# A change to a kernel

A Trainium2 kernel in raw Bass. Each change is traced through the code before it is run; then its result is given, and at the end why.

## The inputs

From the reference program:

~~~python
D_MODEL = 1024
BATCH = 1
SEQ = 256
DEPTH = 2
GRID_W = 64
CTX_LEN = 256
EPS = 1e-6
ROPE_THETA = 10000.0
NEG = -1e30
HEAD_DIM = 64
BLOCK = 128
WINDOW = 128
FOURIER_DIM = D_MODEL // 2
FOURIER_GROUPS = 4
FOURIER_GROUP_DIM = FOURIER_DIM // FOURIER_GROUPS
WIN_HEADS = (D_MODEL // 2) // HEAD_DIM
WIN_KV_HEADS = WIN_HEADS // 4
MIX_IN_DIM = FOURIER_DIM + (WIN_HEADS + 2 * WIN_KV_HEADS) * HEAD_DIM
DIFF_HEADS = D_MODEL // (2 * HEAD_DIM)
FFN_DIM = 2816
N_EXPERTS = 8
TOP_K = 2
EXPERT_DIM = 7 * D_MODEL // 2
kernel_name = "hybrid_fourier_window_diffattn_moe_dit"
_drawn_inputs = setup_inputs
def setup_inputs(seed: int = 0) -> dict:
    key = jax.random.key(seed)
    ks = jax.random.split(key, 20)
    n_even = (DEPTH + 1) // 2
    n_odd = DEPTH // 2
    f32 = jnp.float32
    def w(k, shape, fan_in, gain=1.0):
        return jax.random.normal(k, shape, f32) * (gain * fan_in ** -0.5)
    return {
        "x": jax.random.normal(ks[0], (BATCH, SEQ, D_MODEL), f32),
        "c": jax.random.normal(ks[1], (BATCH, D_MODEL), f32),
        "ctx": jax.random.normal(ks[2], (BATCH, CTX_LEN, D_MODEL), f32),
        "c_ctx": jax.random.normal(ks[3], (D_MODEL,), f32),
        "ada_w": w(ks[4], (DEPTH, D_MODEL, 6 * D_MODEL), D_MODEL, 0.5),
        "ada_b": 0.01 * jax.random.normal(ks[5], (DEPTH, 6 * D_MODEL), f32),
        "norm_g": 1.0 + 0.01 * jax.random.normal(ks[6], (DEPTH, 4, D_MODEL), f32),
        "mix_in_w": w(ks[7], (n_even, D_MODEL, MIX_IN_DIM), D_MODEL),
        "mix_out_w": w(ks[8], (n_even, D_MODEL, D_MODEL), D_MODEL),
        "win_sink": 0.5 * jax.random.normal(ks[9], (n_even, WIN_HEADS), f32),
        "diff_qkv_w": w(ks[10], (n_odd, D_MODEL, 3 * D_MODEL), D_MODEL),
        "diff_out_w": w(ks[11], (n_odd, D_MODEL, D_MODEL), D_MODEL),
        "diff_lambda": 0.1 * jax.random.normal(ks[12], (n_odd, 4, HEAD_DIM), f32),
        "diff_subln_g": 1.0 + 0.01 * jax.random.normal(ks[13], (n_odd, 2 * HEAD_DIM), f32),
        "ffn_in_w": w(ks[14], (n_even, D_MODEL, 2 * FFN_DIM), D_MODEL),
        "ffn_out_w": w(ks[15], (n_even, FFN_DIM, D_MODEL), FFN_DIM),
        "router_w": w(ks[16], (n_odd, D_MODEL, N_EXPERTS), D_MODEL),
        "expert_in_w": w(ks[17], (n_odd, N_EXPERTS, D_MODEL, 2 * EXPERT_DIM), D_MODEL),
        "expert_out_w": w(ks[18], (n_odd, N_EXPERTS, EXPERT_DIM, D_MODEL), EXPERT_DIM),
    }
def setup_inputs(seed=0):
    import zlib
    import numpy as np
    out = dict(_drawn_inputs(seed))
    spreads = {}
    factors = {'norm_g': 3.357, 'win_sink': 64.0, 'diff_subln_g': 26.904}
    for name, (base, spread) in spreads.items():
        noise = np.random.default_rng([zlib.crc32(name.encode()), seed]).standard_normal(out[name].shape)
        drawn = base * np.exp(spread * noise) if base else spread * noise
        out[name] = __import__('jax').numpy.asarray(drawn.astype(out[name].dtype))
    for name, factor in factors.items():
        out[name] = (out[name] * factor).astype(out[name].dtype)
    return out
~~~

## The kernel

This version passes the check below. Parts that the changes do not touch are left out, as marked.

~~~python
from contextlib import ExitStack
import math
import numpy as np
import concourse.bass as bass
from concourse import mybir
F32 = mybir.dt.float32
F32R = mybir.dt.float32r
I32 = mybir.dt.int32
BF16 = mybir.dt.bfloat16
ACT = mybir.ActivationFunctionType
ALU = mybir.AluOpType
AX_X = mybir.AxisListType.X
P = 128
D = 1024
DK = D // P
SEQ = 256
TILES = 4
XT = 2
# ... lines 19 to 23 left out
NE = 8
ED = 3584
CAP = 96
GROUP = 32
# ... lines 28 to 31 left out
SCALE = HD ** -0.5
LAM_INIT = 0.8 - 0.6 * math.exp(-0.3)
RAW = 6
SPL = 3
BLK = 2048
# ... lines 37 to 47 left out
BANKS = {CAP: (512,) * 5 + (128,), SMALL: (512,) * 3 + (256,)}
def upto(cap, bank):
    return {CAP: (1, 2, 3, 4, 5, 6), SMALL: (1, 2, 3, 6, 6, 6)}[cap][bank]
def pass_upto(cap, bank):
    return {CAP: (1, 2, 3, 4, 5), SMALL: (1, 2, 5)}[cap][bank]
TURN_ORDER = {CAP: (4, 5, 0, 1, 2, 3), SMALL: (0, 1, 2, 3)}
def turned_upto(cap, bank):
    return {CAP: {4: 1, 0: 2, 1: 3, 2: 4, 3: 5}, SMALL: {0: 1, 1: 2, 2: 3, 3: 5}}[cap][bank]
def kept_upto(cap, bank):
# ... lines 57 to 72 stand in the diff
def first_fetches():
    place = {b: s for s, b in enumerate([b for b in USES if b[0] != "O"][:IN_SLOTS] +
                                        [b for b in USES if b[0] == "O"][:OUT_SLOTS])}
    free = {s: USE_AT[b] for b, s in place.items()}
    fills, count, fetches = {b: 1 for b in place}, [1] * (IN_SLOTS + OUT_SLOTS), []
    for b in USES:
        if b in place:
            continue
        fits = [s for s in free if s < IN_SLOTS or b[0] == "O"]
# ... lines 82 to 90 left out
def capacity(rnd, e):
    return SMALL if rnd == 0 and e in SMALL_PLACES else CAP
# ... lines 93 to 100 left out
def sums_at(i, place):
# ... lines 102 to 105 left out
    at = 2 * (i - 6) + place - 1
# ... lines 107 to 112 left out
T_ID, T_TRI, T_ROPE, T_DFT = 0, 128, 384, 576
T_MOE = T_DFT + 1280
T_ALL = T_MOE + 128 * 3 + 16
def constant_tables():
# ... lines 117 to 122 left out
    for tile in range(XT):
        tok = tile * P + r
        for axis, pos in enumerate((tok // 64, tok % 64)):
            ang = (pos[:, None].astype(np.float32) * inv[None, :]).astype(np.float64)
            at = T_ROPE + tile * 32 + axis * 16
# ... lines 128 to 144 left out
def backbone(nc, x, c, ctx_in, c_ctx, ada_w, ada_b, norm_g, mix_in_w, mix_out_w, win_sink, diff_qkv_w,
# ... lines 146 to 150 left out
    RES = sb("residual", [P, TILES, D])
    ID = sb("ident", [P, P])
    CST = sb("cond_stationary", [P, DK, 32])
# ... lines 154 to 162 left out
    RSTD = sb("rstd", [P, 16])
# ... lines 164 to 168 left out
    SUMS = sb("row_sums", [P, 4])
# ... lines 170 to 172 left out
    GSUB = sb("subln_col", [P, 2])
# ... lines 174 to 176 left out
    ORD = sb("order", [1, NE], I32)
# ... lines 178 to 188 left out
    PA = sb("pos_assign", [P, NE + 1, 2, XT])
    CUR = sb("cur_pa", [P, 2, XT])
    def area(*specs):
        with ExitStack() as s:
            return [s.enter_context(nc.sbuf_tensor(n, sh, dt)) for n, sh, dt in specs]
    R0 = RAW * BLK
    W0 = 2 * SPL * BLK + 8192
    WRAW, WHI, WLO, HT, WORK, MODB, T2 = area(
        ("w_raw", [P, RAW, BLK], F32), ("w_hi", [P, SPL, BLK], F32R), ("w_lo", [P, SPL, BLK], F32R),
        ("h_t", [P, 2, DK, 512], F32R), ("work", [P, 12288], F32), ("mod_buf", [P, 1536], F32), ("tables", [P, 512], F32))
    _, ASP = area(("pad_a", [P, R0 + W0 + 12288], F32), ("act_split", [P, 2, 2, 512], F32R))
# ... lines 200 to 217 stand in the diff
        n = int(np.prod(dims))
        v = WORK[:, off:off + n]
        if len(dims) == 1:
            return v
        names = "abcd"[:len(dims)]
        return v.rearrange(f"p ({' '.join(names)}) -> p {' '.join(names)}",
                           **{k: d for k, d in zip(names[1:], dims[1:])})
    F_N = work(0, TILES, 512)
    V0 = work(2048, TILES, P)
# ... lines 227 to 243 left out
    OA = work(10240, XT, D)
    ROT1 = MODB[:, 0:512]
    XN = {0: work(5120, TILES, D), 1: work(0, TILES, D), 2: work(4096, TILES, D)}
    TF = {0: work(0, 2, 512), 1: work(4096, 2, 512), 2: work(8192, 2, 512)}
    JUNK0 = work(1024, D)
    POST = {0: (work(5120, 2, D), work(7168, D), (work(8192, D), work(10240, D)), work(9216, D)),
            1: (work(0, 2, D), work(2048, D), (work(11264, D), work(10240, D)), work(3072, D)),
            2: (POST2[:, 0:1, :], POST2[:, 1, :], POST2[:, 2, :], POST2[:, 3, :]),
# ... lines 252 to 258 stand in the diff
    SINKU = SINK.rearrange("p (k j) -> p j k", k=2)
    TRI, ROPE = T2[:, 0:256], T2[:, 256:448]
    UPPER, ONES, IOTA, IOTA8 = TM[:, 0:P], TM[:, P:2 * P], TM[:, 2 * P:3 * P], TM[:, 3 * P:3 * P + 16]
    mod = nc.dram_tensor("mod_scratch", [2, 2, 6 * D], F32, kind="Internal").ap()
    ps = stack.enter_context(nc.psum_tensor("ps", [P, 8, 512], F32))
    PSF = ps.rearrange("p b n -> p (b n)")
    def sem(name):
        return stack.enter_context(nc.semaphore(name))
# ... lines 267 to 270 left out
    w_landed = [sem(f"w_landed{i}") for i in range(IN_SLOTS + OUT_SLOTS)]
# ... lines 272 to 347 left out
    v_even = sem("v_even")
    v_odd = sem("v_odd")
    lam_dve = sem("lam_dve")
    lam_exp = sem("lam_exp")
# ... lines 352 to 358 stand in the diff
    router_cols = sem("router_cols")
    bias_rdy = sem("bias_rdy")
    parts_rdy = sem("parts_rdy")
    parts_evac = sem("parts_evac")
    x_scaled = sem("x_scaled")
    counts_rdy = sem("counts_rdy")
    logits_rdy = sem("logits_rdy")
# ... lines 366 to 379 left out
    tr_bank = sem("tr_bank")
    actt_bank = sem("actt_bank")
    ptt_ready = sem("ptt_ready")
    pt_done = sem("pt_done")
    gate_done = sem("gate_done")
    y_hi = sem("y_hi")
    y_lo = sem("y_lo")
    comb_rdy = sem("comb_rdy")
    acc_done = sem("acc_done")
# ... lines 389 to 427 left out
    for n, (kind, i) in enumerate(raw_order):
        s = n % RAW
        total[s] += 16 * (len(blocks[i]) if kind == "w" else 1)
        if kind == "w":
            slot_w[i], land_w[i] = s, total[s]
        else:
            slot_a[i], land_a[i] = s, total[s]
# ... lines 435 to 440 stand in the diff
                return work(4096, ED)
            return work(0, ED) if s == KEEP else WMOE[:, at:at + ED]
        return (work(7680, BLK), WMOE[:, 22528:24576], XW[:])[s - IN_SLOTS]
    LATER_SLOTS = (0, 1, 2, 3)
    def nth(kind, i):
        return i + {"G": 0, "U": DK, "O": 2 * DK}[kind]
# ... lines 447 to 470 left out
    UNIT_BANK = {0: ((0, 1, 2, 3), (4, 5, 6, 7)), 1: ((0, 1, 2, 3), (4, 5, 6, 7)), 2: ((0, 1, 2, 3), (2, 3, 6, 7))}
    block = stack.enter_context(nc.Block())
    @block.sync
    def _(sp):
        sp.dma_start(MROW[0:8, 0, :], c[0].rearrange("(k p) -> k p", p=P)).then_inc(crow_in, 16)
        sp.dma_start(MROW[8:16, 0, :], c_ctx.rearrange("(k p) -> k p", p=P)).then_inc(crow_in, 16)
        sp.dma_start(ID[:], tables[:, T_ID:T_ID + P]).then_inc(crow_in, 16)
        for t in range(XT):
            sp.dma_start(RES[:, t, :], x[0, t * P:(t + 1) * P, :]).then_inc(x_in, 16)
        for n, (kind, i) in enumerate(raw_order):
            if n >= RAW:
                was, j = raw_order[n - RAW]
                if was == "w":
                    sp.wait_ge(lo_done, j + 1)
                elif j < PE_ADA:
                    sp.wait_ge(ada_used, j + 1)
                else:
                    sp.wait_ge(ada_added, j - PE_ADA + 1)
            slot = n % RAW
            if kind == "ada":
                sp.dma_start(WRAW[:, slot, :], ada_block(i)).then_inc(landed[slot], 16)
                continue
            for src, dims, p0, pn in blocks[i]:
                sp.dma_start(slot_view(slot, dims, p0, pn), src).then_inc(landed[slot], 16)
            if i == 0:
                for t in range(XT):
                    sp.dma_start(RES[:, XT + t, :], ctx_in[0, t * P:(t + 1) * P, :]).then_inc(ctx_in_sem, 16)
            if i == 2:
                sp.dma_start(T2[:, 0:448], tables[:, T_TRI:T_TRI + 448]).then_inc(tab_in, 16)
                sp.dma_start(DFT, tables[:, T_DFT:T_DFT + 1280]).then_inc(tab_in, 16)
                sp.dma_start(SINK[:], win_sink.broadcast_to([P, 8])).then_inc(tab_in, 16)
                sp.dma_start(GSUB[:, 0:1], diff_subln_g.rearrange("a p -> p a")).then_inc(small_in, 16)
                sp.dma_start(RW[:], router_w[0].rearrange("(k p) e -> p k e", p=P)).then_inc(small_in, 16)
        def fetch(rnd, kind, e, i, order=None):
            done = w_landed[moe_slot(rnd, kind, e, i)]
            w = moe_view(rnd, kind, e, i)
            place = order[e] if order else e
            if kind == "O":
                rows = expert_out_w[0, place, 256 * i:256 * i + 256, :]
                sp.dma_start(w, rows.rearrange("(p j) n -> p j n", j=2)).then_inc(done, 16)
            else:
                c0 = 0 if kind == "G" else ED
                sp.dma_start(w, expert_in_w[0, place, i * P:(i + 1) * P, c0:c0 + ED]).then_inc(done, 16)
        def experts(rnd):
            if rnd == 0:
                sp.wait_ge(lo_done, B_MOE - 4)
                fetch(0, "G", 0, 0)
                sp.wait_ge(lo_done, B_MOE - 2)
                fetch(0, "G", 0, 1)
                sp.wait_ge(scores, U0 + U1)
                fetch(0, "G", 0, 2)
                fetch(0, "O", 0, 0)
                sp.wait_ge(pv_done, U0 + U1)
                fetch(0, "G", 0, 4)
                sp.wait_ge(lo_done, B_MOE)
                fetch(0, "G", 0, 3)
                sp.wait_ge(used, B_MOE)
# ... lines 528 to 535 stand in the diff
                        sp.wait_ge(order_rdy, 1)
                        order += [sp.value_load(ORD[0:1, j:j + 1], min_val=0, max_val=NE - 1) for j in RANK_AT[1:]]
                    sp.wait_ge(used, B_MOE + after)
                    fetch(0, kind, e, i, order)
                return
            sp.wait_ge(used, moe_base(rnd))
            with sp.Fori(0, NE) as e:
                for kind in ("G", "U"):
                    for i in range(DK):
                        n = nth(kind, i)
                        sp.wait_ge(used, moe_base(rnd) + e * EB +
                                   (n - LATER_IN + 1 if n >= LATER_IN else 2 * DK - LATER_IN + n + 1 - EB))
                        fetch(rnd, kind, e, i)
                for i in range(ED // 256):
                    n = nth("O", i)
                    sp.wait_ge(used, moe_base(rnd) + e * EB +
# ... lines 552 to 554 left out
        sp.wait_ge(flag_rdy, 1)
        more = sp.value_load(CNT[0:1, 0:1], min_val=0, max_val=1)
        with sp.If(more > 0):
            for rnd in range(1, ROUNDS):
                experts(rnd)
            sp.wait_ge(over_rdy, XT)
        sp.end_ifs()
        for t in range(XT):
            sp.wait_ge(fin_rdy, t + 1)
            sp.dma_start(out[0, t * P:(t + 1) * P, :], POST[3][2][t]).then_inc(out_done, 16)
        sp.wait_ge(out_done, 16 * XT)
    @block.gpsimd
    def _(pool):
        def bias(g):
            for c_ in range(4):
                at = 2048 * (g % 3) + 512 * c_
                src = ada_b[g // 3:g // 3 + 1, at:at + 512].broadcast_to([2, 512])
                pool.dma_start(MT[32 * c_:32 * c_ + 2, g % 2, :], src).then_inc(bias_in[g % 2], 16)
        def store(g):
            pool.wait_ge(ada_out, g + 1)
            for c_ in range(4):
                at = 2048 * (g % 3) + 512 * c_
                pool.dma_start(mod[g // 3, :, at:at + 512],
                               MT[32 * c_:32 * c_ + 2, g % 2, :]).then_inc(mod_stored[g], 16)
# ... lines 579 to 589 left out
        def gate_rows(p):
            layer, piece, gi = [(0, 2, 1), (0, 5, 3), (1, 2, 1)][p]
            gb, ngb = POST[p][0], POST[p][1]
            for st in range(gb.shape[1]):
                src = mod[layer, st:st + 1, piece * D:(piece + 1) * D]
                pool.dma_start(gb[:, st, :], src.broadcast_to([P, D])).then_inc(gate_in, 16)
            pool.dma_start(ngb, norm_g[layer, gi:gi + 1, :].broadcast_to([P, D])).then_inc(gate_in, 16)
# ... lines 597 to 620 left out
        pool.dma_start(T2[:, 0:256], lam_row.broadcast_to([P, 256])).then_inc(lam_in, 16)
# ... lines 622 to 629 left out
    def _(act):
        at = [0]
        def hi_upto(n):
            for b in range(at[0], min(n, B_MOE)):
# ... lines 634 to 636 left out
                act.activation(WHI[:, b % SPL, :], WRAW[:, slot_w[b], :], ACT.Copy).then_inc(hi_done, 1)
            at[0] = max(at[0], n)
        squared = [0]
        def sqrt(c0, n, count=D, of=None):
            act.wait_ge(*(of or (sq_done, squared[0])))
            act.activation(STD[:, c0:c0 + n], SS[:, c0:c0 + n], ACT.Sqrt, bias=EPSC[:],
                           scale=1.0 / count).then_inc(std_ready, 1)
# ... lines 644 to 648 left out
        def norm_hi(s, st, ahead=None):
            for u in range(4):
# ... lines 651 to 654 left out
                act.activation(HT[:, 0, 2 * u:2 * u + 2, 256 * st:256 * st + 256],
                               TF[s][:, n % 2, :].rearrange("p (k t) -> p k t", k=2), ACT.Copy).then_inc(ht_hi, 1)
# ... lines 657 to 661 left out
        def xn(s, event_n, tiles):
            act.wait_ge(rstd_ready, event_n)
            for t in tiles:
                act.activation(XN[s][:, t, :], RES[:, t, :], ACT.Copy, scale=RSTD[:, 4 + t:5 + t]).then_inc(xn_ready, 1)
# ... lines 666 to 689 left out
        def act_hi_part(k):
# ... lines 691 to 695 left out
            act.activation(act_split(0, k), ACTF[:, k, :], ACT.Copy).then_inc(hidden_hi, 1)
# ... lines 697 to 700 left out
        act.activation(CST[:, :, 0:2], ps[:, 7, 0:16].rearrange("p (s k) -> p k s", s=2),
                       ACT.Copy).then_inc(cond_rdy, 1)
# ... lines 703 to 708 left out
        for h in range(2):
            act.activation(WHI[:, 0, 1024 * h:1024 * h + 1024], WRAW[:, slot_w[0], 1024 * h:1024 * h + 1024],
                           ACT.Copy).then_inc(hi_half if h == 0 else hi_done, 1)
        at[0] = 1
# ... lines 713 to 727 left out
        act.activation(F_N, ps[:, 0:4, :], ACT.Copy).then_inc(f_copied, 1)
# ... lines 729 to 737 left out
        act.activation(V0[:, 2:4, :], ps[:, 2:4, P:2 * P], ACT.Copy).then_inc(kv_ctx, 1)
        for n in range(9):
            if n < 8:
# ... lines 741 to 743 left out
                act.activation(AT0[:, n % 2, :], ps[:, 4 + n % 2, :], ACT.Copy).then_inc(at_ready, 1)
            if n >= 1:
                u = n - 1
                act.wait_ge(dft2, u + 1)
                act.activation(HT[:, 0, u % 4, 256 * (u // 4):256 * (u // 4) + 256], ps[:, Z_BANK[u % 2], 0:256],
                               ACT.Copy).then_inc(z_hi, 1)
        act.wait_ge(qk_tr, 1)
        act.activation(KT0, ps[:, 0, :], ACT.Copy).then_inc(qk_evac, 1)
        for j in range(4):
            act.wait_ge(qk_tr, j + 2)
            act.activation(QT0[:, j, :], ps[:, (j + 1) % 4, :], ACT.Copy).then_inc(qk_evac, 1)
        def exps0(u):
# ... lines 756 to 759 left out
            for kv in range(2):
                act.activation(PR0[:, p + kv, 0:nk], ps[:, p + kv, 0:nk], ACT.Exp, bias=NEGM[:, p + kv:p + kv + 1],
                               scale=SCALE, accum_out=SUMS[:, p + kv:p + kv + 1])
            act.activation(ES[:, p:p + 2], TS[:, p:p + 2], ACT.Exp).then_inc(exps, 1)
        def output0(u):
            t, j = u // 4, u % 4
            act.wait_ge(pv_done, u + 1)
            act.activation(HT[:, 0, 4 + j, t * P:t * P + P], ps[:, 6, 0:P], ACT.Copy).then_inc(z_hi, 1)
        exps0(0)
        exps0(1)
        for u in range(U0):
            nc_ = 4 if u < 8 else 2
            for kv in range(2):
# ... lines 773 to 775 left out
                act.activation(PTU[:, u % 2, kv, 0:nc_, :],
                               ps[:, 4 + kv, 0:nc_ * P].rearrange("p (c q) -> p c q", c=nc_),
                               ACT.Copy).then_inc(pt_even if kv == 0 else pt_odd, 1)
# ... lines 779 to 805 left out
        def nat_evac_q(n):
            act.wait_ge(nat_tr, n + 1)
            if n < 2:
                act.activation(QT1[:, 4 * n:4 * n + 4, :],
                               ps[:, 4 * n:4 * n + 2, :].rearrange("p b (j t) -> p (b j) t", j=2),
                               ACT.Copy).then_inc(nat_evac, 1)
            else:
                k0, b0, b2 = 4 * (n - 2), QKV_BANK[n][0], QKV_BANK[n][2]
                act.activation(KT1[:, k0:k0 + 2, :], ps[:, b0:b0 + 2, :], ACT.Copy)
                act.activation(KT1[:, k0 + 2:k0 + 4, :], ps[:, b2:b2 + 2, :], ACT.Copy).then_inc(nat_evac, 1)
        for n in range(6):
# ... lines 817 to 826 left out
            if n in (2, 3):
                act.wait_ge(nat_tr, n)
                b2 = QKV_BANK[n][2]
                act.activation(NAT[:, 2:4, :], ps[:, b2:b2 + 2, :], ACT.Copy).then_inc(nat_ctx, 1)
            if n >= 4:
                b0 = QKV_BANK[n][0]
                act.activation(V1[:, 0:2, 512 * (n - 4):512 * (n - 4) + 512], ps[:, b0:b0 + 2, :],
                               ACT.Copy).then_inc(v_even, 1)
# ... lines 835 to 851 left out
        def heads_hi(t):
            for b in range(2):
                act.wait_ge(o_tr, 2 * t + b + 1)
                act.activation(ZT[:, 0, 4 * b:4 * b + 4, P * t:P * t + P],
                               ps[:, HEAD_BANK[t] + b, :].rearrange("p (h q) -> p h q", h=4), ACT.Copy,
                               scale=GSUB[:, 1:2]).then_inc(z_hi, 1)
        exps1(0)
        exps1(1)
        for u in range(U1):
# ... lines 861 to 864 left out
            act.activation(PT2[:, p, :, :], ps[:, 4 + p, :].rearrange("p (c q) -> p c q", c=4),
                           ACT.Copy).then_inc(pt_even if p == 0 else pt_odd, 1)
# ... lines 867 to 881 left out
        def logit_parts(t):
            act.wait_ge(parts_rdy, t + 1)
            act.activation(PART[:, t, :], ps[:, 6, P * t:P * t + P], ACT.Copy).then_inc(parts_evac, 1)
# ... lines 885 to 888 left out
        for b in range(2):
            act.wait_ge(h_tr, b + 1)
            act.activation(HTF[:, 4 * b:4 * b + 4, 0:P], ps[:, 4 + b, :].rearrange("p (k t) -> p k t", k=4),
                           ACT.Copy).then_inc(h_evac, 1)
        logit_parts(0)
        for t in range(XT):
            act.wait_ge(post_done, 9 + t)
            square(RES[:, t, :], POST[2][3], 4 + t)
        sqrt(4, 2)
# ... lines 898 to 906 stand in the diff
            def hte(e, cap):
                g = NE * rnd + e
                for k in range(DK):
                    if k % 4 == 0:
                        act.wait_ge(gather_rdy, 2 * g + k // 4 + 1)
                    bank, at = gather_at(k)
                    act.activation(HTE[:, k, 0:cap], ps[:, bank, at * cap:(at + 1) * cap], ACT.Identity,
                                   bias=COL[:, k:k + 1], scale=ACOL[:, 0, k:k + 1]).then_inc(hte_ready, 1)
            def silu(e):
                g, cap = NE * rnd + e, capacity(rnd, e)
                for b, n in enumerate(BANKS[cap]):
                    if b + 1 < len(BANKS[cap]):
                        act.wait_ge(in_done, 10 * g + pass_upto(cap, b))
                    else:
# ... lines 921 to 940 stand in the diff
                    for p0, np_, bank, c0, nc_, q0, d0 in half:
                        ins = act.activation(YS[q0:q0 + np_, 0, d0:d0 + nc_], ps[p0:p0 + np_, bank, c0:c0 + nc_],
                                             ACT.Copy)
                    ins.then_inc(y_hi, 1)
            if rnd:
                with act.Fori(0, NE) as e:
                    hte(e, CAP)
                    silu(e)
                    transposed(e)
                    yhi(e)
                return
# ... lines 952 to 976 stand in the diff
                act.wait_ge(acc_done, 4 * NE * rounds - 1 + 2 * t)
                if t:
                    act.wait_ge(sq, 1)
                act.activation(POST[3][3], YACC[:, t, :], ACT.Square, accum_out=SS[:, 4 + t:5 + t]).then_inc(sq, 1)
            act.wait_ge(sq, XT)
            act.activation(STD[:, 4:4 + XT], SS[:, 4:4 + XT], ACT.Sqrt, bias=EPSC[:], scale=1.0 / D).then_inc(std, 1)
# ... lines 983 to 990 left out
    def _(pe):
        def mm(out_, l, r, first, last):
            return pe.matmul(out_, l, r, start=first, stop=last, skip_group_check=True)
# ... lines 994 to 1009 left out
        def norm_tr_stage(s, st):
# ... lines 1011 to 1016 left out
            for u in range(4):
                if st == 0 and u == 3 and s:
                    pe.wait_ge(cols_read, s + 1)
                bank = UNIT_BANK[s][st][u]
# ... lines 1021 to 1025 left out
        def linear(b, src, streams, banks, before=None, done=None, between=None):
# ... lines 1027 to 1080 left out
        for n in range(9):
# ... lines 1082 to 1090 left out
            if n >= 1:
# ... lines 1092 to 1099 left out
                mm(z, DFT[:, 1152:1280], AT0[:, u % 2, 256:512], False, True).then_inc(dft2, 1)
# ... lines 1101 to 1329 left out
        mm(ps[:, 7, 96:96 + NE], ONES, RBIAS[:, 0, :], True, True).then_inc(bias_rdy, 1)
# ... lines 1331 to 1335 left out
        fold(1).then_inc(logits_rdy, 1)
        pe.wait_ge(assign_rdy, 1)
        before, every = COUNT[:, 0, :], COUNT[:, 1, :]
        mm(ps[:, 5, 0:8], before, ASB[:, 0, :], True, True)
        mm(ps[:, 5, 8:16], before, ASB[:, 1, :], True, False)
# ... lines 1341 to 1347 stand in the diff
        def in_block(cap, k, w, hold, ended):
            first, last = k == 0, k == DK - 1
            for b, n in enumerate(BANKS[cap]):
                if first:
                    hold(b)
                for q in range(4):
                    if cap == SMALL:
                        tg, cols = q % 2, w[:, ED // 2 * (q // 2) + 512 * b:ED // 2 * (q // 2) + 512 * b + n]
                    elif b == 5:
                        tg, cols = 2, w[:, 3072 + 256 * (q // 2):3328 + 256 * (q // 2)].rearrange(
                            "p (d j) -> p j d", j=2)[:, q % 2, :]
                    elif q < 3:
                        tg, cols = q, w[:, 512 * b:512 * b + 512]
                    else:
                        tg, cols = b % 3, w[:, 2560 + 512 * (b // 3):3072 + 512 * (b // 3)]
                    ins = mm(ps[group(q), b, 0:n], HTE[:, k, group(tg)], cols, first, last)
# ... lines 1364 to 1366 left out
        def hidden(m, j, tg):
            c_, half = m // 2, m % 2
            if c_ < 5:
                tile, q = 4 * c_ + 2 * half + j, tg
# ... lines 1371 to 1382 stand in the diff
                last = m == 13 and j == 1
                for tg in range(3):
                    mm(ps[group(tg), 6, :], hidden(m, j, tg), w[:, j, 0:512], first, last)
                mm(ps[group(3), 6, :], hidden(m, j, 0), w[:, j, 512:1024], first, last)
                for n, (tg, c_) in enumerate(QUARTERS):
                    ins = mm(ps[group(n), 7, 0:256], hidden(m, j, tg),
                             w[:, j, 512 + 256 * c_:768 + 256 * c_], first, last)
            return ins
        def small_out_block(m, w):
            for j in range(2):
                first = m == 0 and j == 0
                last = m == 13 and j == 1
                for n in range(4):
                    c_, tg = n // 2, n % 2
# ... lines 1397 to 1399 left out
        def experts(rnd):
            def gather(e):
                g, cap = NE * rnd + e, capacity(rnd, e)
                pe.wait_ge(onehot_rdy, g + 1)
                if not isinstance(g, int) or g:
                    before = capacity(rnd, e - 1) if rnd == 0 else CAP
                    pe.wait_ge(pt_done, g)
                    pe.wait_ge(actt_bank, 6 * (g - 1) + (2 if before == CAP else 0))
# ... lines 1408 to 1421 stand in the diff
                g, cap = NE * rnd + e, capacity(rnd, e)
                def turn():
                    if not isinstance(g, int) or g:
                        pe.wait_ge(pt_done, g)
                    for t in range(XT):
                        ins = pe.transpose(ps[0:cap, 5, P * (t + 1):P * (t + 2)], ONEHOT[:, 0 if rnd else e % 2, t, 0:cap], ID[:])
                    ins.then_inc(ptt_ready, 1)
                banks = [b for b in TURN_ORDER[cap] if b < 5]
                for b in TURN_ORDER[cap]:
# ... lines 1431 to 1435 left out
                    if b < 5:
                        ins.then_inc(tr_bank, step(turned_upto, cap, banks, banks.index(b)))
# ... lines 1438 to 1442 left out
            def product(kind, e, i):
                g, cap = NE * rnd + e, capacity(rnd, e)
                if kind == "O":
                    if i == 0:
                        pe.wait_ge(actt_bank, 6 * g + 6)
                    return (out_block if cap == CAP else small_out_block)(i, weights(kind, e, i)).then_inc(used, 1)
                def hold(b):
                    if kind == "U":
                        pe.wait_ge(silu_bank, 6 * g + upto(cap, b))
                    elif b >= 4:
                        pe.wait_ge(hte_ready, DK * g + 4 * (b - 3))
                    elif not isinstance(g, int) or g:
                        pe.wait_ge(actt_bank, 6 * (g - 1) + kept_upto(capacity(rnd, e - 1) if rnd == 0 else CAP, b))
                def ended(b, ins):
                    ins.then_inc(in_done, pass_upto(cap, b) - (pass_upto(cap, b - 1) if b else 0))
                if kind == "G":
                    pe.wait_ge(hte_ready, DK * g + i + 1)
                in_block(cap, i, weights(kind, e, i), hold, ended).then_inc(used, 1)
            if rnd:
                with pe.Fori(0, NE) as e:
                    g = NE * rnd + e
                    pe.wait_ge(y_lo, 2 * g)
                    pe.wait_ge(acc_done, 4 * g + 1)
# ... lines 1466 to 1472 left out
                    pe.wait_ge(y_lo, 2 * g + 2)
                    pe.wait_ge(pt_done, g + 1)
                    for i in range(4):
                        combine(e, i, i)
                return
            gather(0)
            for kind in ("G", "U"):
                for k in range(DK):
                    product(kind, 0, k)
# ... lines 1482 to 1513 stand in the diff
                    for k in range(DK):
                        ins = mm(ps[:, 4 + k // 4, P * (k % 4):P * (k % 4) + P], ID[0:DK, k:k + 1].broadcast_to([DK, P]),
                                 MROW[0:DK, 0, :], True, True)
                    ins.then_inc(gate_spread, 1)
            pe.wait_ge(acc_done, 4 * NE - 3)
            for i in range(4):
                pe.wait_ge(y_lo, 2 * e + 1 + i % 2)
                combine(e, i, i)
# ... lines 1522 to 1529 left out
    def _(dve):
        at = [0]
        links = [0]
        def link(ins):
            links[0] += 1
            ins.then_inc(dve_chain, 1)
            dve.wait_ge(dve_chain, links[0])
# ... lines 1537 to 1614 left out
        def gated(p, t):
            gb, _, tmp, _ = POST[p]
            return dve.tensor_tensor(tmp[t % 2].rearrange("p (a b) -> p a b", a=2), ps[:, 2 * t:2 * t + 2, :],
                                     gb[:, t // 2, :].rearrange("p (a b) -> p a b", a=2), ALU.mult)
        def gated_product(t):
            gb, _, tmp, _ = POST[2]
# ... lines 1621 to 1695 left out
        def ctx_norm(u):
            if u == 3:
# ... lines 1698 to 1700 left out
                dve.tensor_scalar(XN[0][:, 3, :], RES[:, 3, :], RSTD[:, 7:8], None, ALU.mult).then_inc(xn_ready, 1)
# ... lines 1702 to 1758 left out
        def add_block(a):
# ... lines 1760 to 1762 left out
            for st, total_ in enumerate(ADA_SUM[g]):
                c_ = CST[:, k, st:st + 1]
# ... lines 1765 to 1877 left out
        link(dve.scalar_tensor_tensor(out=ACOL[:, 0, :], in0=COL[:, DK:2 * DK], scalar=1.0, in1=COL[:, 32:40],
                                      op0=ALU.add, op1=ALU.mult))
# ... lines 1880 to 1902 left out
        dve.sem_inc(x_scaled, 1)
# ... lines 1904 to 1909 left out
        dve.wait_ge(logits_rdy, 1)
# ... lines 1911 to 1913 left out
        def first_max(lg, m, i_, oh):
# ... lines 1915 to 1918 left out
            link(dve.tensor_tensor(oh, io8, i_.broadcast_to(wide), ALU.is_equal))
        first_max(L, M1, I1, O1)
        link(dve.scalar_tensor_tensor(out=L2, in0=O1, scalar=NEG, in1=L, op0=ALU.mult, op1=ALU.add))
        first_max(L2, M2, I2, O2)
        link(dve.tensor_tensor(ASB[:], O1, O2, ALU.add))
        dve.sem_inc(assign_rdy, 1)
# ... lines 1925 to 1930 stand in the diff
            dve.wait_ge(e_ready, 1)
            link(dve.tensor_scalar(GT, EX, 1.0, None, ALU.add))
            link(dve.reciprocal(GA, GT))
            link(dve.tensor_tensor(GB, GA, EX, ALU.mult))
            link(dve.tensor_tensor(EQ, O1, GA.broadcast_to(wide), ALU.mult))
            link(dve.tensor_tensor(CD, O2, GB.broadcast_to(wide), ALU.mult))
# ... lines 1937 to 1959 left out
        def experts(rnd):
            def onehot(src, e):
                g, cap, at = NE * rnd + e, capacity(rnd, e), 0 if rnd else e % 2
                if rnd or e >= 2:
                    dve.wait_ge(ptt_ready, g if rnd else g - 1)
                dve.tensor_copy(CUR[:], src).then_inc(cur_done, 1)
                dve.wait_ge(cur_done, g + rnd + 1)
                for t in range(XT):
# ... lines 1968 to 1973 stand in the diff
                    for p0, np_, bank, c0, nc_, q0, d0 in half:
                        ins = dve.tensor_tensor(YS[q0:q0 + np_, 1, d0:d0 + nc_], ps[p0:p0 + np_, bank, c0:c0 + nc_],
                                                YS[q0:q0 + np_, 0, d0:d0 + nc_].bitcast(F32), ALU.subtract)
                    ins.then_inc(y_lo, 1)
            def gate(e, place):
                dve.wait_ge(acc_done, 4 * (NE * rnd + e) + 1)
                dve.tensor_copy(GCUR[:], G9[:, :, bass.ds(place + 1, 1)]).then_inc(gate_done, 1)
                dve.wait_ge(gate_done, NE * rnd + e + 1)
            def accumulate(e, i, bank):
                g, (t, h) = NE * rnd + e, (i // 2, i % 2)
                dve.wait_ge(comb_rdy, 4 * g + i + 1)
                dve.wait_ge(acc_done, 4 * g + 1)
                o = YACC[:, t, 512 * h:512 * h + 512]
                dve.scalar_tensor_tensor(out=o, in0=ps[:, bank, :], scalar=GCUR[:, t, :], in1=o,
                                         op0=ALU.mult, op1=ALU.add).then_inc(acc_done, 1)
            def product(e):
                g, cap = NE * rnd + e, capacity(rnd, e)
                for b, n in enumerate(BANKS[cap]):
                    dve.wait_ge(silu_bank, 6 * g + upto(cap, b))
                    if b + 1 < len(BANKS[cap]):
                        dve.wait_ge(in_done, 10 * g + 5 + pass_upto(cap, b))
                    else:
                        dve.wait_ge(used, used_at(rnd, "U", e, DK - 1))
                    dve.tensor_tensor(sil(b, n), sil(b, n), ps[:, b, 0:n], ALU.mult).then_inc(
                        prod_bank, upto(cap, b) - (upto(cap, b - 1) if b else 0))
            def place_of(e):
                return PA[:, bass.ds(e, 1), :, :].rearrange("p o a t -> p (o a) t")
            if rnd:
                dve.wait_ge(gather_rdy, NE * rnd * 2)
                if rnd == 1:
                    less = RANK[:, 2, :].unsqueeze(2).broadcast_to([P, NE, XT])
                    dve.tensor_tensor(PA[:, 0:NE, 0, :], PA[:, 0:NE, 0, :], less, ALU.subtract).then_inc(caps_taken, 1)
                    dve.wait_ge(caps_taken, 1)
                dve.tensor_scalar(PA[:, :, 0, :], PA[:, :, 0, :], -float(CAP), None, ALU.add).then_inc(cur_done, 1)
                dve.wait_ge(cur_done, 9 * rnd)
# ... lines 2009 to 2014 stand in the diff
                        accumulate(e, i, i)
                dve.wait_ge(acc_done, 4 * NE * (rnd + 1) + 1)
                return
            onehot(PA[:, 0, :, :], 0)
            dve.wait_ge(counts_rdy, 1)
            expert_order()
            overflow_flag()
            expert_gates()
            dve.memset(YACC[:], 0.0).then_inc(acc_done, 1)
# ... lines 2024 to 2048 stand in the diff
        def finish(lk, sq, std, rdy):
            gb, _, tmp, _ = POST[3]
            dve.wait_ge(gate_kept, 2)
            for t in range(XT):
                lk(dve.tensor_tensor(tmp[t], YACC[:, t, :], gb[:, 0, :], ALU.mult))
            dve.wait_ge(sq, XT)
            rstd(4, 2, D, lk, (std, 1))
# ... lines 2056 to 2093 left out
~~~

## The check

Each version is built for the chip and then run in the instruction-level simulator with its race detector on. The run must end, and the outputs must be finite and agree with the reference within bounds. A version can fail by a data race, a semaphore race, a deadlock, NaN or inf, wrong values, a read of memory that it has not written, or a refusal by the build. The simulator fills memory that was never written with NaN and refuses most reads of bytes that still belong to an earlier tile.

## Change 1, to the kernel above

~~~diff
--- before.py
+++ after.py
@@ -57,16 +57,14 @@
     return {CAP: {4: 1, 5: 2, 0: 3, 1: 4, 2: 5, 3: 6}, SMALL: {0: 1, 1: 2, 2: 3, 3: 6}}[cap][bank]
 def step(count, cap, banks, i):
     return count(cap, banks[i]) - (count(cap, banks[i - 1]) if i else 0)
-LATE = 3
 def first_round():
     order = [("G", 0, k) for k in range(DK)] + [("U", 0, k) for k in range(DK)]
     for e in range(NE - 1):
-        ins = [("G", e + 1, k) for k in range(DK)] + [("U", e + 1, k) for k in range(DK)]
-        for i, b in enumerate(ins):
-            order += [b] + ([("O", e, i - LATE)] if i >= LATE else [])
-        order += [("O", e, m) for m in range(2 * DK - LATE, ED // 256)]
+        for k in range(DK - 1):
+            order += [("G", e + 1, k), ("O", e, 2 * k), ("O", e, 2 * k + 1)]
+        order += [("G", e + 1, DK - 1)] + [("U", e + 1, k) for k in range(DK)]
     return order + [("O", NE - 1, m) for m in range(ED // 256)]
-IN_SLOTS, OUT_SLOTS = 8, 3
+IN_SLOTS, OUT_SLOTS = 9, 3
 KEEP = 4
 USES = first_round()
 USE_AT = {b: n for n, b in enumerate(USES)}
@@ -200,18 +198,18 @@
     _, ZT, P1, PT1 = area(("pad_z", [P, R0 + W0 - 8192], F32), ("z_t1", [P, 2, DK, 256], F32R), ("p1", [P, 4, 512], F32),
                           ("pt1", [P, 4, 256], F32))
     _, POST2 = area(("pad_p", [P, R0 + W0 - 4096], F32), ("post2", [P, 4, D], F32))
-    (WMOE, HTE, YS, PTR, YACC, ONEHOT, ACT20, SIL5) = area(
+    (WMOE, HTE, YS, PTR, YACC, ONEHOT, SIL5) = area(
         ("w_moe", [P, R0 + 2 * SPL * BLK], F32), ("h_te", [P, DK, CAP], F32), ("y_split", [P, 2, D], F32R),
-        ("onehot_t", [P, 2, 2 * P], F32R), ("y_acc", [P, XT, D], F32), ("onehot", [P, 2, XT, CAP], F32),
-        ("act_t_end", [P, P], F32), ("silu_end", [P, P], F32))
+        ("onehot_t", [P, 2 * P], F32R), ("y_acc", [P, XT, D], F32), ("onehot", [P, 2, XT, CAP], F32),
+        ("silu_end", [P, P], F32))
     _, XW = area(("pad_x", [P, R0 + W0 - BLK], F32), ("w_extra", [P, BLK], F32))
-    _, HN = area(("pad_b", [P, R0 + W0 + 12288], F32), ("h_nat", [P, XT, D], F32))
+    _, WLATE, SIL34 = area(("pad_b", [P, R0 + W0 + 9728], F32), ("w_late", [P, ED], F32), ("silu_more", [P, 2, 512], F32))
     TM = RES[:, 2, 0:400]
     SIL = RES[:, 2:4, :].rearrange("p a b -> p (a b)")[:, 512:2048]
     def sil(bank, n=512):
         if bank < 3:
             return SIL[:, 512 * bank:512 * bank + n]
-        return SIL5[:] if bank == 5 else WMOE[:, (3584, 7680)[bank - 3]:(3584, 7680)[bank - 3] + n]
+        return SIL5[:] if bank == 5 else SIL34[:, bank - 3, 0:n]
     def act_split(part, k):
         return ASP[:, part, k, :] if k < 2 else HT[:, part, (k - 2) % 8, :]
     def work(off, *dims):
@@ -252,7 +250,6 @@
             3: (work(3072, 1, D), None, (work(0, D), work(1024, D)), work(2048, D))}
     HTF = work(10240, DK, 256)
     ARW = CST[:, :, 0:NE]
-    ACTT = work(9728, 2560)
     MT = MODB[:, 0:1024].rearrange("p (g n) -> p g n", g=2)
     PT2 = PT1.rearrange("p a b -> p (a b)").rearrange("p (u c q) -> p u c q", u=2, c=4)
     PTU = PT0.rearrange("p a b -> p (a b)").rearrange("p (u k c q) -> p u k c q", u=2, k=2, c=4)
@@ -352,7 +349,6 @@
     o_raw = sem("o_raw")
     o_norm = sem("o_norm")
     o_tr = sem("o_tr")
-    hn_done = sem("hn_done")
     h_tr = sem("h_tr")
     h_evac = sem("h_evac")
     h_evac_dve = sem("h_evac_dve")
@@ -435,6 +431,8 @@
     def moe_base(rnd):
         return B_MOE + NE * EB * rnd
     def slot_view_moe(s):
+        if s == IN_SLOTS - 1:
+            return WLATE[:]
         if s < IN_SLOTS:
             at = (8192, 0, -4096, 4096, -1, 11776, 15360, 18944)[s]
             if s == 2:
@@ -528,8 +526,10 @@
                 for k in range(5, DK):
                     fetch(0, "G", 0, k)
                 fetch(0, "O", 0, 1)
-                sp.wait_ge(hn_done, XT)
+                sp.wait_ge(x_scaled, 1)
                 fetch(0, "O", 0, 2)
+                sp.wait_ge(logits_rdy, 1)
+                fetch(0, "U", 0, 0)
                 order = [0]
                 for (kind, e, i), after in FETCHES:
                     if len(order) == 1 and e:
@@ -898,9 +898,6 @@
         act.wait_ge(h_tr, 4)
         act.activation(HTF[:, 4:8, P:2 * P], ps[:, 1, :].rearrange("p (k t) -> p k t", k=4), ACT.Copy).then_inc(h_evac, 1)
         logit_parts(1)
-        act.wait_ge(x_scaled, 1)
-        for t in range(XT):
-            act.activation(HN[:, t, :], RES[:, t, :], ACT.Copy, scale=RSTD[:, 4 + t:5 + t]).then_inc(hn_done, 1)
         act.wait_ge(d_ready, 1)
         act.activation(LG[:, 9, :, 0:1], LG[:, 9, :, 1:2], ACT.Exp).then_inc(e_ready, 1)
         def experts(rnd):
@@ -921,20 +918,13 @@
                         act.wait_ge(used, used_at(rnd, "G", e, DK - 1))
                     act.activation(sil(b, n), ps[:, b, 0:n], ACT.Silu).then_inc(
                         silu_bank, upto(cap, b) - (upto(cap, b - 1) if b else 0))
-            def turned(e):
-                cap = capacity(rnd, e)
-                act.wait_ge(ptt_ready, NE * rnd + e + 1)
-                act.activation(PTR[0:cap, 0 if rnd else e % 2, :], ps[0:cap, 5, P:3 * P], ACT.Copy).then_inc(pt_done, 1)
             def transposed(e):
                 g, cap = NE * rnd + e, capacity(rnd, e)
                 order = TURN_ORDER[cap]
                 for i, b in enumerate(order):
                     n = BANKS[cap][b]
-                    act.wait_ge(*((ptt_ready, g + 1) if b == 5 else (tr_bank, 5 * g + turned_upto(cap, b))))
-                    act.activation(ACT20[:] if b == 5 else ACTT[:, 512 * b:512 * b + n], ps[:, b, 0:n],
-                                   ACT.Copy).then_inc(actt_bank, step(kept_upto, cap, order, i))
-                    if i == 1:
-                        turned(e)
+                    act.wait_ge(*((pt_done, g + 1) if b == 5 else (tr_bank, 5 * g + turned_upto(cap, b))))
+                    act.activation(sil(b, n), ps[:, b, 0:n], ACT.Copy).then_inc(actt_bank, step(kept_upto, cap, order, i))
             def yhi(e):
                 act.wait_ge(used, used_at(rnd, "O", e, ED // 256 - 1))
                 for half in PIECES[capacity(rnd, e)]:
@@ -952,25 +942,21 @@
             hte(0, CAP)
             silu(0)
             for e in range(NE):
-                if e == NE - 1:
-                    yhi(e - 1)
                 transposed(e)
                 if e == NE - 1:
                     break
                 hte(e + 1, capacity(0, e + 1))
-                if e:
-                    yhi(e - 1)
                 if e == 1:
                     act.wait_ge(flag_rdy, 1)
                     flag.append(act.value_load(CNT[0:1, 0:1], min_val=0, max_val=1))
                 silu(e + 1)
+                yhi(e)
             act.wait_ge(gate_spread, 1)
             for h in range(2):
                 act.activation(POST[3][0][:, 0, 512 * h:512 * h + 512], ps[:, 4 + h, :], ACT.Copy).then_inc(gate_kept, 1)
             yhi(NE - 1)
         flag = []
         experts(0)
-        act.wait_ge(hn_done, XT)
         act.activation(STD[:, 0:1], EPSC[:], ACT.Sqrt, bias=EPSC[:], scale=1.0 / D)
         def finish(rounds, sq, std):
             for t in range(XT):
@@ -1341,7 +1327,6 @@
         mm(ps[:, 5, 8:16], every, ASB[:, 0, :], False, True).then_inc(pos_rdy, 1)
         mm(ps[:, 7, 16:24], every, ASB[:, 0, :], True, False)
         mm(ps[:, 7, 16:24], every, ASB[:, 1, :], False, True).then_inc(counts_rdy, 1)
-        pe.wait_ge(hn_done, XT)
         QUARTERS = [(1, 0), (1, 1), (2, 0), (2, 1)]
         def group(tg):
             return slice(GROUP * tg, GROUP * tg + GROUP)
@@ -1371,12 +1356,14 @@
             elif c_ == 5 or tg < 2:
                 tile, q = 4 * (tg if c_ == 5 else 3 + tg) + 2 * half + j, 3
             else:
-                return ACT20[:, 32 * (2 * half + j):32 * (2 * half + j) + GROUP]
-            return ACTT[:, P * tile + 32 * q:P * tile + 32 * q + GROUP]
+                tile, q = 20, 2 * half + j
+            at = P * (tile % 4) + 32 * q
+            return sil(tile // 4)[:, at:at + GROUP]
         def small_hidden(m, j, tg):
             c_, x = m // 7, m % 7
-            at = P * (2 * x + j) + 32 * (2 * c_ + tg)
-            return ACTT[:, at:at + GROUP]
+            tile = 2 * x + j
+            at = P * (tile % 4) + 32 * (2 * c_ + tg)
+            return sil(tile // 4)[:, at:at + GROUP]
         def out_block(m, w):
             for j in range(2):
                 first = m == 0 and j == 0
@@ -1408,14 +1395,14 @@
                 for k in range(DK):
                     bank, at = gather_at(k)
                     for t in range(XT):
-                        ins = mm(ps[:, bank, at * cap:(at + 1) * cap], HN[:, t, k * P:(k + 1) * P],
+                        ins = mm(ps[:, bank, at * cap:(at + 1) * cap], RES[:, t, k * P:(k + 1) * P],
                                  ONEHOT[:, 0 if rnd else e % 2, t, 0:cap], t == 0, t == XT - 1)
                     if k % 4 == 3:
                         ins.then_inc(gather_rdy, 1)
             def combine(e, i, bank):
                 cap, (t, h) = capacity(rnd, e), (i // 2, i % 2)
                 for q in range(2):
-                    ins = mm(ps[:, bank, :], PTR[0:cap, 0 if rnd else e % 2, t * P:(t + 1) * P],
+                    ins = mm(ps[:, bank, :], PTR[0:cap, t * P:(t + 1) * P],
                              YS[0:cap, q, 512 * h:512 * h + 512], q == 0, q == 1)
                 ins.then_inc(comb_rdy, 1)
             def transposes(e):
@@ -1482,32 +1469,29 @@
             for e in range(NE - 1):
                 transposes(e)
                 gather(e + 1)
-                product("G", e + 1, 0)
-                product("G", e + 1, 1)
-                if e:
-                    pe.wait_ge(y_lo, 2 * e)
-                    combine(e - 1, 0, 6)
-                    combine(e - 1, 1, 7)
-                product("G", e + 1, 2)
-                if e:
-                    for i in range(2, 4):
-                        pe.wait_ge(acc_done, 4 * e - 5 + i + 1)
-                        combine(e - 1, i, 4 + i)
-                for i in range(LATE, 2 * DK):
-                    product(*(("G", e + 1, i) if i < DK else ("U", e + 1, i - DK)))
-                    if i == LATE:
+                for k in range(DK - 1):
+                    product("G", e + 1, k)
+                    if k == 0:
                         pe.wait_ge(acc_done, 4 * e + 1)
-                    product("O", e, i - LATE)
-                for m in range(2 * DK - LATE, ED // 256):
-                    product("O", e, m)
+                    product("O", e, 2 * k)
+                    product("O", e, 2 * k + 1)
+                product("G", e + 1, DK - 1)
+                for k in range(DK):
+                    product("U", e + 1, k)
+                    if k == 2:
+                        pe.wait_ge(y_lo, 2 * e + 2)
+                        pe.wait_ge(pt_done, e + 1)
+                        combine(e, 0, 6)
+                        combine(e, 1, 7)
+                    if k == 4:
+                        for i in range(2, 4):
+                            pe.wait_ge(acc_done, 4 * e - 1 + i + 1)
+                            combine(e, i, 4 + i)
             e = NE - 1
             transposes(e)
-            pe.wait_ge(y_lo, 2 * e)
+            pe.wait_ge(acc_done, 4 * e + 1)
             for m in range(ED // 256):
                 product("O", e, m)
-                if m == 1:
-                    for i in range(4):
-                        combine(e - 1, i, i)
                 if m == 3:
                     pe.wait_ge(gate_row, 1)
                     pe.wait_ge(pt_done, NE)
@@ -1925,6 +1909,8 @@
         link(dve.tensor_tensor(DF, M2, M1, ALU.subtract))
         dve.sem_inc(d_ready, 1)
         link(dve.tensor_tensor(PA[:, 0:NE, 1, :], O1.rearrange("p t e -> p e t"), O2.rearrange("p t e -> p e t"), ALU.add))
+        link(dve.tensor_tensor(PA[:, 0:NE, 1, :], PA[:, 0:NE, 1, :],
+                               RSTD[:, 4:4 + XT].unsqueeze(1).broadcast_to([P, NE, XT]), ALU.mult))
         dve.wait_ge(pos_rdy, 1)
         link(dve.tensor_copy(PA[:, 0:NE, 0, :], ps[:, 5, 0:16].rearrange("p (t e) -> p e t", t=2)))
         def expert_gates():
@@ -1968,6 +1954,10 @@
                     ins = dve.tensor_scalar(ONEHOT[:, at, t, 0:cap], IOTA[:, 0:cap], CUR[:, 0, t:t + 1],
                                             CUR[:, 1, t:t + 1], ALU.is_equal, ALU.mult)
                 ins.then_inc(onehot_rdy, 1)
+            def turned(e):
+                cap = capacity(rnd, e)
+                dve.wait_ge(ptt_ready, NE * rnd + e + 1)
+                dve.tensor_scalar(PTR[0:cap, :], ps[0:cap, 5, P:3 * P], 0.0, None, ALU.is_gt).then_inc(pt_done, 1)
             def ylo(e):
                 for h, half in enumerate(PIECES[capacity(rnd, e)]):
                     dve.wait_ge(y_hi, 2 * (NE * rnd + e) + h + 1)
@@ -2009,6 +1999,7 @@
                 with dve.Fori(0, NE) as e:
                     onehot(place_of(e), e)
                     product(e)
+                    turned(e)
                     ylo(e)
                     gate(e, e)
                     for i in range(4):
@@ -2024,25 +2015,23 @@
             order = [0] + [dve.value_load(ORD[0:1, j:j + 1], min_val=0, max_val=NE - 1) for j in RANK_AT[1:]]
             onehot(place_of(order[1]), 1)
             product(0)
+            def totals(e, banks):
+                ylo(e)
+                gate(e, order[e])
+                for i, bank in enumerate(banks):
+                    accumulate(e, i, bank)
             for e in range(NE - 1):
-                if e:
-                    ylo(e - 1)
-                    gate(e - 1, order[e - 1])
-                    for i in range(4):
-                        accumulate(e - 1, i, 6 + i % 2)
+                turned(e)
                 if e + 2 < NE:
                     onehot(place_of(order[e + 2]), e + 2)
                 if e == 1:
                     flag.append(dve.value_load(CNT[0:1, 0:1], min_val=0, max_val=1))
                     dve.wait_ge(last_gate_in, 32)
                     dve.tensor_tensor(MROW[0:DK, 0, :], MROW[0:DK, 0, :], MROW[0:DK, 1, :], ALU.mult).then_inc(gate_row, 1)
+                totals(e, (6, 7, 6, 7))
                 product(e + 1)
-            e = NE - 1
-            for x, bank in ((e - 1, 0), (e, 0)):
-                ylo(x)
-                gate(x, order[x])
-                for i in range(4):
-                    accumulate(x, i, i)
+            turned(NE - 1)
+            totals(NE - 1, range(4))
             dve.wait_ge(acc_done, 4 * NE + 1)
         flag = []
         experts(0)
~~~

### Trace

1. The diff, hunk by hunk.
- 57: `first_round` now lists G k with O 2k and O 2k+1, then G 7, then U 0..7; `IN_SLOTS` goes from 8 to 9.
- 200: `ACT20` and `HN` go, `PTR` becomes single; `WLATE` [P, 3584] and `SIL34` [P, 2, 512] sit behind a pad of R0+W0+9728; `sil(3)` and `sil(4)` move to `SIL34`.
- 252, 352: `ACTT` and `hn_done` go.
- 435: slot 8 is `WLATE`.
- 528: O(0,2) waits on `x_scaled`; a new fetch of U(0,0) follows `logits_rdy`.
- 898 to 952: ScalarE loses the `HN` copies and `turned`; `transposed` writes `sil(b)`; `yhi(e)` follows `silu(e+1)`.
- 1341 to 1482: TensorE loses the `hn_done` wait; `hidden` reads `sil`; `gather` reads `RES`; the loop is reordered.
- 1925 to 2024: VectorE scales `PA` by `RSTD`, gains `turned` (PSUM bank 5 to `PTR`) and `totals`.

2. Space. R0 = 12288 and W0 = 20480 floats. The main area ends at 32768+12288+1536+512 = 47104. `WLATE` spans 42496 to 46080, and `SIL34` 46080 to 47104, so the total does not grow. `WLATE` covers `WORK[9728:12288]` and `MODB[0:1024]`; `SIL34` covers `MODB[1024:1536]` and `T2`. Out slot 0, `work(7680, BLK)`, ends at 9728, exactly where `WLATE` starts.

3. Is `WLATE` filled while old tenants are live? `first_fetches` gives the first 9 non-O uses, G0..G7 and U(0,0), slots 0..8, which matches the hand fetch. `HTF = work(10240, DK, 256)` lies inside it. The fetch follows `sp.wait_ge(logits_rdy, 1)`, raised by `fold(1)`. The Trainium skill (TensorE: Matmul & The Clock Gate) states that matmuls end in program order, so earlier router matmuls over `HTF` are finished. The ScalarE writes of `HTF` sit behind `h_evac`; the lines that wait on it, and the placement of `PART`, are left out. `POST[1]` temporaries at 10240 and 11264 belong to an earlier stage.

4. The O(0,2) fetch into `XW` (30720 to 32768), inside `POST2`. `POST[2][3]` is `POST2[:, 3, :]`, the junk output of ScalarE's `square`. Those squares precede `sqrt(4, 2)`, whose result VectorE needs for `RSTD`; `x_scaled` released the old `RSTD` read, so it follows them.

5. Gather from `RES`. Old value: sum over tokens of RES·rstd·onehot. New: the one-hot carries assign·rstd through `CUR[:, 1, t]`, which gives the same product. Tiles 0 and 1 of `RES` are disjoint from `TM` and `SIL` in tiles 2 and 3. Ordering: `pe.wait_ge(onehot_rdy, g + 1)` follows the linked multiply, which follows `x_scaled` on VectorE. The `[P, NE, XT]` broadcast indexes tile last, like `PA`. `is_gt 0.0` restores 0/1 because rstd is positive; it has one PSUM input and an F32R SBUF output, the type `ylo` already gives `YS` from VectorE. The last ScalarE `Sqrt` into `STD[:, 0:1]` loses its `hn_done` wait, but later ScalarE waits stand before it.

6. `transposed` overwrites `sil(b)`, the source of the transposes. For b < 5 it waits on `tr_bank`, raised as each PSUM bank is filled. If bank b is filled from `sil(b)` alone, the wait closes the hazard; lines 1431 to 1435 decide this and are left out. For b = 5, `pt_done` ≥ g+1 follows `ptt_ready`, which follows bank 5's transposes in the passing order, and it keeps ScalarE and VectorE apart on bank 5. Indices: tile 20 gives `sil(5)[:, 32q:32q+32]`, inside 128 columns. SMALL tiles 0..13 reach `sil(3)` columns below 256, matching `BANKS`.

7. Does `silu(e+1)` overwrite hidden values that O(e) still reads? It waits on `in_done` ≥ 10g + `pass_upto`, raised in the last G block. In the new order G(e+1, 7) comes after O(e, 13): k = 6 issues O 12 and O 13. With matmuls ending in order, that wait closes it. In the `Fori` rounds `silu(e+1)` follows `yhi(e)`, which waits on the last O.

8. The single `PTR`. `turned(e+1)` waits on `ptt_ready` ≥ e+2, from `transposes(e+1)`, which TensorE issues after all four `combine(e)`. `combine` waits on `pt_done` ≥ e+1. For e = 7, `pe.wait_ge(pt_done, NE)` at m = 3 precedes it. In later rounds `pe.wait_ge(pt_done, g + 1)` is printed.

9. Banks 6 and 7, and `YS`.
- e = 0: O(0,0) waits on `acc_done` ≥ 1, the memset. `yhi(0)` waits on O(0,13). The combines wait on `y_lo` ≥ 2. `combine(0,2,6)` waits on 0−1+2+1 = 2, accumulate 0 done; i = 3 waits on 3.
- e = 3: O waits on 13, all of expert 2; the combines wait on `y_lo` 8, then 14 and 15.
- e = 7: 29 before O(7,0); the final `4*NE - 3` = 29 is already met.
- `yhi(e)` rewrites `YS` after O(e,13), which follows `combine(e-1)`. `ylo(e-1)` is covered by `acc_done` ≥ 4e+1.

10. Bank 5. `turned(e)` on VectorE reads it. `gather(e+1)` waits on `pt_done` ≥ g and `actt_bank`. For CAP the count 2 includes bank 5's copy; for SMALL `pt_done` suffices. VectorE's `product(e)` precedes `turned(e)`, and its reads end before the transposes by the unprinted waits. The gate spread at e = 7 writes banks 4 and 5 after `actt_bank` ≥ 48 and `pt_done` ≥ 8.

11. Cycles, e = 0.
- ScalarE: `transposed(0)` needs `turned(0)`, VectorE's next step after `product(0)`. Then `hte(1)`; `silu(1)` after G(1,7); `yhi(0)`.
- TensorE: U(1,0) needs `silu_bank`, U(1,2) passes, then `y_lo` ≥ 2 needs `yhi(0)` and `ylo(0)`.
- VectorE reaches `ylo(0)` after `onehot(2)`, which waits on `ptt_ready` ≥ 1. `gate(0)` needs 1. The accumulates need the combines. `product(1)` needs U(1,7), issued after `combine(0,3)`.
- At e = 1 `last_gate_in` and `flag_rdy` stand before `totals(1)` and `silu(2)`; their producers do not depend on those in the printed lines.
- The last trip: `turned(7)`, `gate_spread` at m = 3, `yhi(7)`, `totals(7)`; no cycle appears.

12. One-hot buffers. `onehot(e+2)` writes slot e%2 after `ptt_ready` ≥ e+1, so the turn of e and `gather(e)` are done. `ptt_ready`, `pt_done` and `acc_done` each keep one producer engine.

13. Later rounds fetch through `LATER_SLOTS` 0..3. The freed `WMOE` pieces at 3584 and 7680 no longer hold `sil`; the out-slot index `s - IN_SLOTS` follows the constant. Runs of consecutive O uses with 3 out slots depend on `FETCHES`, whose lines are partly left out; `after` refers to earlier uses.

14. Weighing. No printed line shows a fault certain on every schedule. The riskiest new access is the DMA of U(0,0) into `WLATE` over `HTF` and `MODB`, closed on the printed lines by `sp.wait_ge(logits_rdy, 1)`. Next come the first `silu` write of `SIL34` over `T2`, behind `in_done`, and the in-place copy into `sil(b)`, behind `tr_bank`. A data race through an unprinted tenant of those bytes remains possible. The forecast is a pass.

Verdict before the run: it passes the check (chance of passing: 66 in 100).

### Result

The version passed the check. It also gave the right result on a Trainium2 chip.

## Why change 1 passed

A near version failed with a data race:

~~~text
PsumBankConflict: PSUM bank conflict (core 0): Activation READ(ps) and the earlier DVE READ(ps) both use PSUM bank 5, partitions 0-31, and nothing orders them: the earlier instruction is DVE instruction #678 and engine Activation is only synchronized with DVE instructions through #677.
Prior Instruction I-15591 : DVE TensorScalarPtr wait:S[ptt_ready]>=1 out=[dt.float32r@onehot_t_set:[[256, 96], [1, 256]]] in=[dt.float32@ps_set+2688:[[4096, 96], [1, 256]], 0] op0=AluOpType.is_gt reverse0=False op1=AluOpType.bypass reverse1=False apply_transpose=False is_tensor_scalar_addr=False is_scalar_tensor_tensor=False is_tensor_tensor_scan=False negate_second_output=False  update:S[pt_done]++1
[cut]
~~~

From that version to this one:

~~~diff
--- before.py
+++ after.py
@@ -924,5 +924,5 @@
                 for i, b in enumerate(order):
                     n = BANKS[cap][b]
-                    act.wait_ge(*((ptt_ready, g + 1) if b == 5 else (tr_bank, 5 * g + turned_upto(cap, b))))
+                    act.wait_ge(*((pt_done, g + 1) if b == 5 else (tr_bank, 5 * g + turned_upto(cap, b))))
                     act.activation(sil(b, n), ps[:, b, 0:n], ACT.Copy).then_inc(actt_bank, step(kept_upto, cap, order, i))
             def yhi(e):
~~~

The tightest place is PSUM bank 5. The change moves `turned` from ScalarE to VectorE, so two engines now read that bank: VectorE reads `ps[0:cap, 5, P:3 * P]` into `PTR`, and ScalarE's `transposed` copies `ps[:, 5, 0:128]` (128 from `BANKS[CAP]`) into `sil(5)`. In the kernel before the change both reads stood on ScalarE's queue behind `ptt_ready`, so no second engine read the bank at that point.

The line that keeps it right is `act.wait_ge(*((pt_done, g + 1) if b == 5 else ...))`: `turned` raises `pt_done` on its own read, so ScalarE starts after VectorE has finished.

The near version kept `(ptt_ready, g + 1)` there, the wait that also releases `turned`. Its message shows I-15591, `wait:S[ptt_ready]>=1`, the `is_gt` read at `ps_set+2688` = 5·512 + 128, 96 partitions by 256 columns, as DVE #678, with Activation synchronized only through #677. The Activation side is cut; the one line that differs is the wait before the b = 5 copy, and `ptt_ready` ≥ 1 on the VectorE side gives g = 0.

The columns are disjoint (0 to 127 against 128 to 383). The rule comes from the message and from the Trainium skill (PSUM — Partial Sum Buffer): two engines on one bank and quadrant collide, read against read and on disjoint columns too. The near version on a chip: not run.

The trace in hindsight. The forecast was right. Step 6 decided it: `pt_done` ≥ g+1 "keeps ScalarE and VectorE apart on bank 5".

Step 14 ranked the `WLATE` fetch as the riskiest access and left bank 5 off its list, although that is where the near version failed.

Steps 3, 4, 6, 10, 11 and 13 rested partly on left-out lines: the tenants of `WLATE`, the VectorE waits before `x_scaled`, the source of each transpose, the waits before the transposes, the producers of `last_gate_in` and `flag_rdy`, and `FETCHES`. The pass settles those doubts for the paths that these inputs ran; whether the rounds under `sp.If(more > 0)` ran is not shown.

To carry over. When a PSUM read moves from ScalarE to VectorE, list every other engine's access to that bank and quadrant, reads of other columns included, and check that one is ordered after the other's completion, for instance by a wait on its completion semaphore, and not merely after the shared producer's.
